# A change to a kernel

A Trainium2 kernel in Tile. Each change is traced through the code before it is run; then its result is given, and at the end why.

## The inputs

From the reference program:

~~~python
D_MODEL = 1024
BATCH = 1
SEQ = 256
DEPTH = 2
GRID_W = 64
CTX_LEN = 256
N_Q_HEADS = 8
N_KV_HEADS = 2
GQA_GROUP = N_Q_HEADS // N_KV_HEADS
HEAD_DIM = 64
ATTN_W = N_Q_HEADS * HEAD_DIM
KV_W = N_KV_HEADS * HEAD_DIM
ROPE_THETA = 10000.0
Q_BLOCK = 128
ATTN_SCALE = HEAD_DIM ** -0.5
CHUNK = 128
SG_GROUPS = 4
SG_GROUP_W = 128
SG_W = SG_GROUPS * SG_GROUP_W
FT_GROUPS = 4
FT_GROUP_W = 128
FT_W = FT_GROUPS * FT_GROUP_W
N_BRANCH = 3
BRANCH_W = 512
OFF_Q = 0
OFF_K = OFF_Q + ATTN_W
OFF_V = OFF_K + KV_W
OFF_U = OFF_V + KV_W
OFF_SGV = OFF_U + SG_W
OFF_FT = OFF_SGV + SG_W
OFF_GATE = OFF_FT + FT_W
IN_W = OFF_GATE + N_BRANCH * D_MODEL
D_FF = 2816
N_EXPERTS = 8
TOP_K = 2
D_FF_EXPERT = 3584
N_DENSE = (DEPTH + 1) // 2
N_MOE = DEPTH // 2
DEEPNORM_ALPHA = (2 * DEPTH) ** 0.25
DEEPNORM_BETA = (8 * DEPTH) ** -0.25
LN_EPS = 1e-6
RMS_EPS = 1e-6
kernel_name = "hybrid_gated_attn_sgmlp_fourier_moe_dit"
_drawn_inputs = setup_inputs
def setup_inputs(seed: int = 0) -> dict:
    key = jax.random.key(seed)
    ks = jax.random.split(key, 24)
    def nrm(k, shape, scale):
        return jax.random.normal(k, shape, jnp.float32) * scale
    d = D_MODEL
    col_scale = jnp.ones((IN_W,), jnp.float32).at[OFF_V:OFF_V + KV_W].set(DEEPNORM_BETA)
    return {
        'x': nrm(ks[0], (BATCH, SEQ, d), 1.0),
        'c': nrm(ks[1], (BATCH, d), 1.0),
        'ctx': nrm(ks[2], (BATCH, CTX_LEN, d), 1.0),
        'c_ctx': nrm(ks[3], (d,), 1.0),
        'w_mod': nrm(ks[4], (DEPTH, d, 6 * d), d ** -0.5),
        'b_mod': nrm(ks[5], (DEPTH, 6 * d), 0.02),
        'w_in': nrm(ks[6], (DEPTH, d, IN_W), d ** -0.5) * col_scale,
        'q_norm': 1.0 + nrm(ks[7], (DEPTH, HEAD_DIM), 0.02),
        'k_norm': 1.0 + nrm(ks[8], (DEPTH, HEAD_DIM), 0.02),
        'sg_w': nrm(ks[9], (DEPTH, SG_GROUPS, CHUNK, CHUNK), CHUNK ** -0.5),
        'sg_b': 1.0 + nrm(ks[10], (DEPTH, SG_GROUPS, CHUNK), 0.02),
        'w_branch': nrm(ks[11], (DEPTH, N_BRANCH, BRANCH_W, d), BRANCH_W ** -0.5),
        'w_out': nrm(ks[12], (DEPTH, d, d), d ** -0.5 * DEEPNORM_BETA),
        'ln1_g': 1.0 + nrm(ks[13], (DEPTH, d), 0.02),
        'ln1_b': nrm(ks[14], (DEPTH, d), 0.02),
        'ln2_g': 1.0 + nrm(ks[15], (DEPTH, d), 0.02),
        'ln2_b': nrm(ks[16], (DEPTH, d), 0.02),
        'ffn_w_gate': nrm(ks[17], (N_DENSE, d, D_FF), d ** -0.5),
        'ffn_w_up': nrm(ks[18], (N_DENSE, d, D_FF), d ** -0.5 * DEEPNORM_BETA),
        'ffn_w_down': nrm(ks[19], (N_DENSE, D_FF, d), D_FF ** -0.5 * DEEPNORM_BETA),
        'router': nrm(ks[20], (N_MOE, d, N_EXPERTS), d ** -0.5),
        'exp_w_gate': nrm(ks[21], (N_MOE, N_EXPERTS, d, D_FF_EXPERT), d ** -0.5),
        'exp_w_up': nrm(ks[22], (N_MOE, N_EXPERTS, d, D_FF_EXPERT), d ** -0.5 * DEEPNORM_BETA),
        'exp_w_down': nrm(ks[23], (N_MOE, N_EXPERTS, D_FF_EXPERT, d), D_FF_EXPERT ** -0.5 * DEEPNORM_BETA),
    }
def setup_inputs(seed=0):
    import zlib
    import numpy as np
    out = dict(_drawn_inputs(seed))
    spreads = {}
    factors = {'ctx': 8.0, 'b_mod': 3.443, 'q_norm': 38.826, 'k_norm': 38.886, 'sg_b': 24.69}
    for name, (base, spread) in spreads.items():
        noise = np.random.default_rng([zlib.crc32(name.encode()), seed]).standard_normal(out[name].shape)
        drawn = base * np.exp(spread * noise) if base else spread * noise
        out[name] = __import__('jax').numpy.asarray(drawn.astype(out[name].dtype))
    for name, factor in factors.items():
        out[name] = (out[name] * factor).astype(out[name].dtype)
    return out
~~~

## The kernel

This version passes the check below. Parts that the changes do not touch are left out, as marked.

~~~python
from collections import deque
from contextlib import ExitStack, contextmanager
from itertools import islice
import concourse.bass as bass
import concourse.tile as tile
from concourse import mybir
from concourse.bass import ds
F32 = mybir.dt.float32
F32R = mybir.dt.float32r
BF = mybir.dt.bfloat16
I32 = mybir.dt.int32
AF = mybir.ActivationFunctionType
OP = mybir.AluOpType
AX = mybir.AxisListType
# ... lines 15 to 20 left out
ALPHA = 4.0 ** 0.25
DEPTH = 2
STATIC_PAIRS = 4
MAX_PAIRS = 6
# ... lines 25 to 31 left out
U_FT, U_SGV, U_U, U_Q, U_KV, U_GATE = 0, 2, 4, 6, 8, 9
# ... lines 33 to 49 left out
        self.kind, self.flat, self.aT, self.sums, self.work, self.done = kind, {}, {}, None, {}, 0
        self.shared = self.py = None
        self.small = (False, kind == 'mixed')
# ... lines 53 to 59 left out
class Side:
    def __init__(self, gen):
        self.gen, self.done, self.result = gen, False, None
    def step(self):
        if not self.done:
            try:
                next(self.gen)
            except StopIteration as e:
                self.done, self.result = True, e.value
def ahead(gen, n):
    q = deque()
    for item in gen:
        q.append(item)
        if len(q) > n:
            yield q.popleft()
    yield from q
def mixer_units(l, s):
    inu = lambda u, n=512: [(('w_inu', l, u + i), n) for i in range(n // 256)]
    one = lambda u: [(('w_inu', l, u), 512)]
    P = one(U_FT) + one(U_SGV) + one(U_FT + 1) + one(U_SGV + 1) + inu(U_U) + inu(U_Q)
    if s == 'L':
        P += inu(U_KV, 256) * 2
    gate = lambda n, hh: inu(U_GATE + (n * 2 + hh) * 2)
    branch = lambda n, hh: [(('w_branchu', l, n, hh), 512)]
    for n in (2, 1):
        for hh in range(2):
# ... lines 86 to 93 left out
class Net:
    def __init__(self, ctx, tc, I, O):
        self.tc, self.nc, self.I, self.O = tc, tc.nc, I, O
# ... lines 97 to 109 left out
    def t4(self, shape, dt=F32):
        return self.t4p.tile(shape, dt, name="t4", tag="t4")
    def t2(self, shape, dt=F32):
        return self.t2p.tile(shape, dt, name="t2", tag="t2")
# ... lines 114 to 119 left out
    def sm(self, shape, dt=F32):
        return self.smp.tile(shape, dt, name="sm", tag="sm")
    def mmps(self, shape=(128, 512), dt=F32):
        return self.ps.tile(list(shape), dt, name="mm", tag="mm")
    def sdps(self, shape=(128, 512), dt=F32):
        return self.sd.tile(list(shape), dt, name="sd", tag="sd")
    def trps(self, shape=(128, 4, 128), dt=F32):
        return self.pt.tile(list(shape), dt, name="tr", tag="tr")
    def act_tiles(self, act, t4=None):
        t4 = t4 or self.t4
        act.h.append(t4([128, 4, 256], F32R))
        act.l.append(t4([128, 4, 256], F32R))
    def spawn(self, gen, queue=None):
        w = Side(gen)
        (self.side if queue is None else queue).append(w)
        return w
# ... lines 136 to 143 left out
    def need(self, w):
        while not w.done:
            w.step()
        return w.result
# ... lines 148 to 167 left out
    def split(self, hi, lo, src):
        self.nc.scalar.activation(hi, src, AF.Copy)
        self.nc.vector.tensor_sub(lo, src, hi.bitcast(F32))
# ... lines 171 to 216 left out
    def stats_by_sum(self, x, sums):
        nc = self.nc
        nmu, ss = self.sm([128, 1]), self.sm([128, 1])
        if sums.shape[1] == 2:
            nc.vector.tensor_scalar(nmu, sums[:, 0:1], sums[:, 1:2], -1.0 / D, op0=OP.add, op1=OP.mult)
        else:
            nc.vector.tensor_scalar_mul(nmu, sums, -1.0 / D)
        sq = self.t2([128, D], BF)
        nc.scalar.activation(sq, x, AF.Square, bias=nmu, accum_out=ss)
        nc.vector.tensor_scalar_mul(ss, ss, 1.0 / D)
        return nmu, self.rstd(ss, 1)
# ... lines 228 to 242 left out
    def row(self, src, r=None):
        r = self.t4([128, 1024]) if r is None else r
        self.nc.sync.dma_start(r, src.partition_broadcast(128))
        return r
    def gate_row(self, l, which, s, a=None):
# ... lines 248 to 254 left out
    def setup(self):
        nc, I, c = self.nc, self.I, self.const
# ... lines 257 to 282 left out
    def mix_consts(self):
        nc, I, c = self.nc, self.I, self.mixc
# ... lines 285 to 300 left out
        self.V = c.tile([128, 4, 2, 2, 64], F32R, name="V")
        self.sgw = [c.tile([128, 4, 128], F32R, name=f"sg{i}") for i in range(2)]
    def layer_consts(self, l):
        nc, I, c = self.nc, self.I, self.mixc
# ... lines 305 to 322 left out
    def g_mod(self, l, g, acc=None, load=None):
        nc, I = self.nc, self.I
        acc = acc() if acc else self.mmps()
        ws = [load(I['w_modu'][l, g, u]) for u in range(4)] if load else None
        for u in range(4):
            w = ws[u] if load else self.load(I['w_modu'][l, g, u], 512)
# ... lines 329 to 334 left out
        m = self.t2([128, 512])
        if g in (2, 5):
            bias = self.t2([128, 512])
            nc.gpsimd.memset(bias, 0.0)
            for j in range(2):
                nc.sync.dma_start(bias[32 * j:32 * j + 2, :], I['b_mod'][l, MOD_GROUPS[g][j]].partition_broadcast(2))
# ... lines 341 to 347 left out
        nc.scalar.activation(m, acc, AF.Copy)
# ... lines 349 to 353 left out
        tmp = self.sm([128, 2, 2, 4])
# ... lines 355 to 358 left out
    def g_mod_sums(self, l, g):
        nc, I = self.nc, self.I
        acc = self.modp.tile([128, 1024], F32, name="ma", tag="ma")
        def add(u, w):
            for p in range(2):
# ... lines 364 to 366 left out
                if kt == 0:
                    nc.vector.tensor_scalar(acc, v, c, None, op0=OP.mult)
                else:
                    nc.vector.scalar_tensor_tensor(acc, v, c, acc, op0=OP.mult, op1=OP.add)
        w = None
        for u in range(5):
            if u:
                add(u - 1, w)
            w = self.load(I['w_modu'][l, g, u], 512) if u < 4 else None
# ... lines 376 to 380 left out
        m = self.t2([128, 512])
        if g in (2, 5):
            bias = self.t2([128, 512])
            nc.gpsimd.memset(bias, 0.0)
            for j in range(2):
                nc.sync.dma_start(bias[32 * j:32 * j + 1, :], I['b_mod'][l, MOD_GROUPS[g][j]].partition_broadcast(1))
# ... lines 387 to 393 left out
        nc.scalar.activation(m, ps, AF.Copy)
# ... lines 395 to 402 left out
    def mod_col(self, l, s, which, kt):
        mc = self.mc[l, 3 * which + kt // 4]
        si = 0 if s == 'L' else 1
        return mc[:, si, 1, kt % 4:kt % 4 + 1], mc[:, si, 0, kt % 4:kt % 4 + 1]
    def g_norm(self, xs):
        xn = []
        for b in range(2):
            t = self.t4([128, 1024])
            self.normed(t, xs[b])
            xn.append(t)
            yield
        return xn
    def x_turned(self, xn, kt2):
        p = self.trps([128, 2, 256])
        for m in range(2):
            for b in range(2):
# ... lines 419 to 437 stand in the diff
                self.split_halves(act.h[-1][:, o, 128:256], t[:, :, 128:256])
            else:
                self.split(act.h[-1][:, o, :], act.l[-1][:, o, :], t)
            yield
        return act
    def split_halves(self, out, src):
        o = out.rearrange("p n (i a t) -> p n i a t", a=2, t=64)
        s = src if len(src.shape) == 4 else src.rearrange("p n (i a t) -> p n i a t", a=2, t=64)[:, :, :, 0, :]
        self.nc.scalar.activation(o[:, :, :, 0, :], s, AF.Copy)
        self.nc.vector.tensor_sub(o[:, :, :, 1, :], s, o[:, :, :, 0, :].bitcast(F32))
    def modulate(self, works, l, s, which, queue=None):
        def g():
            yield from self.after(works)
            xn = yield from self.g_norm(self.x[s])
            return (yield from self.g_modulate(Act(), lambda k: self.x_turned(xn, k), l, s, which))
        return self.spawn(g(), queue)
    def zcols(self, l, act, u, n=512):
        ps = [self.mmps((128, n)) for _ in range(2)]
        nu = n // 256
        self.linear(act, [('w_inu', l, u + i) for i in range(nu)], n, list(enumerate(ps)))
        return ps
    def headnorm(self, z, nh, out, w, blk):
        nc = self.nc
        sq = self.t2([128, nh, 64])
        nc.scalar.activation(sq, z, AF.Square)
        ss = self.sm([128, nh])
        nc.vector.tensor_reduce(ss, sq, op=OP.add, axis=AX.X)
        nc.vector.tensor_scalar_mul(ss, ss, 1.0 / 64)
        r = self.rstd(ss, nh)
        zn = self.t2([128, nh, 64])
        nc.vector.tensor_mul(zn, z, r[:, :, None].to_broadcast([128, nh, 64]))
        if blk is None:
# ... lines 470 to 480 left out
    def kv(self, l, act, s):
# ... lines 482 to 484 left out
        for b in range(2):
            z = self.u2([128, 128])
            nc.scalar.activation(z, ps[b][:, 0:128], AF.Copy)
# ... lines 488 to 490 left out
            self.split(vh, vl, v)
            zs.append(z)
        def chain():
            for b in range(2):
                kb = b if s == 'C' else 2 + b
                k = self.t2([128, 2, 64])
                self.headnorm(zs[b].rearrange("p (h d) -> p h d", d=64), 2, k, 'k', None if s == 'C' else b)
                yield
                ks = self.t2([128, 2, 2, 128], F32R)
                nc.scalar.activation(ks[:, :, 0, 0:64], k, AF.Copy)
                nc.scalar.activation(ks[:, :, 0, 64:128], k, AF.Copy)
# ... lines 502 to 508 left out
                for i in range(2):
                    nc.scalar.activation(self.kT[i][:, :, kb * 128:(kb + 1) * 128], p[:, i].bitcast(F32), AF.Copy)
                yield
        return self.spawn(chain())
    def qproj(self, l, act, s):
# ... lines 514 to 516 left out
        for b in range(2):
            z = self.u2([128, 8, 64])
            nc.scalar.activation(z, ps[b].rearrange("p (h d) -> p h d", d=64), AF.Copy)
            zs.append(z)
        def chain():
            qT = [self.t4([128, 4, 256], F32R) for _ in range(2)]
            for b in range(2):
                q = self.t2([128, 8, 64])
# ... lines 525 to 527 left out
                for i in range(2):
                    qs = self.t2([128, 4, 128], F32R)
                    self.split(qs[:, :, 0:64], qs[:, :, 64:128], q[:, 4 * i:4 * i + 4, :])
# ... lines 531 to 534 left out
                    nc.scalar.activation(qT[i][:, :, b * 128:(b + 1) * 128], p.bitcast(F32), AF.Copy)
                    yield
            return qT
        return self.spawn(chain())
    def g_attention(self, s, sq, skv):
        nc = self.nc
        yield from self.after([sq] + skv)
# ... lines 542 to 546 left out
        P, pT = {}, {}
# ... lines 548 to 586 left out
        py = None
        for k in range(len(seq) + 2):
# ... lines 589 to 593 left out
            if k >= 2 and k % 2 == 1:
                h = (k - 3) // 2
                if h % 2 == 0:
                    py = self.trps([128, 2, 256])
# ... lines 598 to 633 left out
    def g_transposed(self, act, src, n, scale=1.0, c0=0):
# ... lines 635 to 692 left out
    def merge(self, l, y, n, hh, ts, acc, first, mid=None):
# ... lines 694 to 706 left out
    def residual_half(self, x, hh, p, gate, alpha, sums=None):
# ... lines 708 to 720 left out
    def finish(self, s, psums, rows, alpha=ALPHA, queue=None):
# ... lines 722 to 731 left out
    def mixer(self, l, s, act, kv_c=None, early=None):
        nc, I = self.nc, self.I
# ... lines 734 to 770 left out
        for hh in range(2):
            ts = self.gates(l, act, 2, hh)
            self.merge(l, self.need(sft), 2, hh, ts, acc, True)
        for hh in range(2):
# ... lines 775 to 780 left out
        rows = self.post_rows(l, s, 0)
        for hh in range(2):
# ... lines 783 to 803 left out
    def ffn(self, sL, sC):
        nc, I = self.nc, self.I
# ... lines 806 to 848 left out
        def down(p):
            for hh in range(2):
                ps = [self.mmps() for _ in range(4)]
                for k in range(2):
                    self.linear(aT, [('ffnu', 22 + 4 * p + 2 * hh + k)], 512, list(enumerate(ps)), k0=4 * k,
                                first=k == 0, last=k == 1)
                for i, s in enumerate('LC'):
                    for b in range(2):
                        self.residual_half(self.x[s][b], hh, ps[2 * i + b], rows[s], ALPHA if p == 0 else 1.0)
            aT.h.clear()
            aT.l.clear()
# ... lines 860 to 864 left out
        rows = {s: self.gate_row(0, 1, s, self.g4([128, 1024])) for s in 'LC'}
# ... lines 866 to 891 left out
    def moe_consts(self):
        nc, I, c = self.nc, self.I, self.moec
# ... lines 894 to 898 left out
        it = ld('iota', [128, 5, 128])
# ... lines 900 to 905 left out
        self.before = ld('before', [128, 2, 8, 8])
        self.gms = c.tile([128, STATIC_PAIRS + 1, 2, 2], F32, name="gms")
        t = self.t2([128, 128])
        nc.sync.dma_start(t, I['tri'])
        nc.vector.tensor_copy(self.tri, t)
    def last_out(self, aT, rows, ps, w):
        nc = self.nc
        x = self.x['L']
        st = [self.sm([128, 2, 6]) for _ in range(2)]
# ... lines 915 to 917 left out
        def res(b, hh):
            self.residual_half(x[b], hh, ps[b][hh], rows[0], ALPHA)
            nc.vector.bn_stats(st[b][:, hh, :], x[b][:, hh * 512:(hh + 1) * 512])
        def post(b):
            for _ in self.g_post(x[b], *rows[1:], st=st[b]):
# ... lines 923 to 926 left out
        def turn(b, xn):
            f = self.t4([128, 8, 128])
            for kt4 in (0, 4):
# ... lines 930 to 932 left out
                for i in range(4):
                    sc, sh = self.mod_col(1, 'L', 1, kt4 + i)
                    if b == 0 or i % 2:
                        a = nc.scalar.activation(f[:, kt4 + i, :], p[:, i, :], AF.Identity, bias=sh, scale=sc)
                    else:
                        v = nc.vector.tensor_scalar(f[:, kt4 + i, :], p[:, i, :], sc, sh, op0=OP.mult, op1=OP.add)
# ... lines 939 to 958 left out
        with self.tc.issue_after(last.ins):
            nc.scalar.activation(self.xs[0][0], xn0, AF.Copy)
# ... lines 961 to 966 left out
    def route(self, logits):
        nc, c = self.nc, self.moec
        V = nc.vector
        L = c.tile([128, 2, 8], F32, name="L")
# ... lines 971 to 973 left out
        cmp = self.t2([128, 2, 8, 16])
# ... lines 975 to 978 left out
        V.tensor_reduce(rank, cmp, op=OP.add, axis=AX.X)
        M = c.tile([128, 2, 8], BF, name="Msel")
        V.tensor_scalar(M, rank, 1.5, None, op0=OP.is_lt)
# ... lines 982 to 988 left out
        two, n = self.sm([128, 8]), self.sm([128, 8])
        V.tensor_scalar(two, p[:, 16:24], 128.5, None, op0=OP.is_gt)
        V.scalar_tensor_tensor(n, p[:, 16:24], 0.5, two, op0=OP.is_gt, op1=OP.add)
        key = self.sm([128, 8])
        V.scalar_tensor_tensor(key, p[:, 16:24], 8.0, self.iota_e[:, 0, :], op0=OP.mult, op1=OP.subtract)
        t = self.t2([128, 8, 8])
# ... lines 995 to 997 left out
        ib = self.sm([128, 8])
        V.tensor_reduce(ib, t, op=OP.add, axis=AX.X)
        d, a, b = (self.t2([128, 12, 8]) for _ in range(3))
# ... lines 1001 to 1003 left out
        V.scalar_tensor_tensor(a, d, 0.0, a, op0=OP.is_ge, op1=OP.mult)
        V.tensor_mul(b, a, self.iota_e[:, 0:1, :].to_broadcast([128, 12, 8]))
        ef = self.sm([128, 6, 2])
        V.tensor_reduce(ef.rearrange("p a b -> p (a b)"), b, op=OP.add, axis=AX.X)
        self.ei = c.tile([128, 2, 6], I32, name="ei")
        V.tensor_copy(self.ei, ef.rearrange("p a b -> p b a"))
        valid = self.sm([128, 6, 2])
        V.tensor_reduce(valid.rearrange("p a b -> p (a b)"), a, op=OP.add, axis=AX.X)
        ld = self.sm([128, 6])
# ... lines 1013 to 1023 stand in the diff
        V.scalar_tensor_tensor(gid, ib[:, None, :].to_broadcast([128, 2, 8]), 128.0,
                               p[:, 0:16].rearrange("p (b e) -> p b e", b=2), op0=OP.mult, op1=OP.add)
        for k in range(2):
            t = self.t2([128, 2, 8])
            V.scalar_tensor_tensor(t, rank, float(k), gid, op0=OP.is_equal, op1=OP.mult)
            V.tensor_reduce(self.gms[:, 0, k, :], t, op=OP.add, axis=AX.X)
        return L, rank, valid
    def choices(self, L, rank, valid, j0):
        nc, c = self.nc, self.moec
        V = nc.vector
        np_ = self.sm([128, 1])
        V.tensor_reduce(np_, valid[:, :, 0], op=OP.add, axis=AX.X)
        V.tensor_scalar_max(self.npairs, np_, float(STATIC_PAIRS))
        ms = self.sm([128, 2, 2])
        for k in range(2):
            t = self.sm([128, 2, 8])
            V.scalar_tensor_tensor(t, rank, float(k), L, op0=OP.is_equal, op1=OP.mult)
            V.tensor_reduce(ms[:, k, :], t, op=OP.add, axis=AX.X)
        d = self.sm([128, 2])
        V.tensor_sub(d, ms[:, 1, :], ms[:, 0, :])
        ex = self.sm([128, 2])
        nc.scalar.activation(ex, d, AF.Exp)
        V.tensor_scalar_add(d, ex, 1.0)
        V.reciprocal(self.gate[:, 0, :], d)
        V.tensor_mul(self.gate[:, 1, :], ex, self.gate[:, 0, :])
        for j in set(range(1, STATIC_PAIRS + 1)) - {j0}:
            V.tensor_scalar_add(self.gms[:, j], self.gms[:, 0], -256.0 * j)
    def long(self, shape, dt):
        if self.nlong == self.longs:
# ... lines 1053 to 1059 stand in the diff
        for b in range(2):
            t = self.t2([128, 2, 128])
            nc.vector.tensor_scalar(t, iota, gm[:, 0, b:b + 1], None, op0=OP.is_equal)
            g = self.gp.tile([128, 256], F32R, name="G", tag="G", bufs=4)
            nc.vector.scalar_tensor_tensor(g.rearrange("p (a t) -> p a t", a=2), iota, gm[:, 1, b:b + 1], t,
                                           op0=OP.is_equal, op1=OP.add)
            G.append(g)
        n = 128 if kind == 'tiny' else 256
        def gathered(kt2):
            p = self.trps([128, 2, n])
            for m in range(2):
                c = slice((2 * kt2 + m) * 128, (2 * kt2 + m + 1) * 128)
                for b in range(2):
                    for i in range(2):
                        nc.tensor.matmul(p[:, m, :], self.xs[b][i][:, c], G[b][:, :n], start=b + i == 0,
                                         stop=b + i == 2)
            return p
        if kind == 'tiny':
            act = self.t4([128, 8, 128])
            for kt2 in range(4):
                self.modulated(act[:, 2 * kt2:2 * kt2 + 2, :], gathered(kt2), 1, 'L', 1, kt2)
# ... lines 1081 to 1087 stand in the diff
        V = nc.vector
        p = self.trps([128, 2, 256], F32R)
        for i in range(2):
            for b in range(2):
                nc.tensor.transpose(p[:, i, b * 128:(b + 1) * 128], G[b][:, i * 128:(i + 1) * 128], self.identr)
        GT = self.gp.tile([128, 2, 256], F32R, name="GT", tag="GT")
        nc.scalar.activation(GT, p.bitcast(F32), AF.Copy)
        yield
        ge = [self.sm([128, 4]) for _ in range(3)]
        for i in range(3):
            V.tensor_scalar(ge[i], gm.rearrange("p k b -> p (k b)"), 128.0 * i, None, op0=OP.is_ge)
        gc = self.sm([128, 2, 2])
        for i in range(2):
            t = self.sm([128, 4])
            V.tensor_sub(t, ge[i], ge[i + 1])
            V.tensor_mul(t, t, self.gate.rearrange("p k b -> p (k b)"))
# ... lines 1104 to 1108 left out
        gate = self.gp.tile([128, 2], F32, name="gslot", tag="gslot")
        if tiny:
# ... lines 1111 to 1115 left out
            for i in range(2):
                s = slice(64 * i, 64 * i + 64)
                V.tensor_reduce(gate[s, 0:1], p[s, i, :], op=OP.add, axis=AX.X)
            yield
            return GT, gate
        for i in range(2):
            for b in range(2):
                nc.tensor.matmul(p[:, i, :], G[b][:, i * 128:(i + 1) * 128], gs[:, i, b, :], start=b == 0, stop=b == 1)
        V.tensor_reduce(gate, p, op=OP.add, axis=AX.X)
        yield
        return GT, gate
    def scatter(self, ys, GT, alpha, b, hh, sums=None):
        p = self.mmps()
# ... lines 1129 to 1139 stand in the diff
            for b in range(2):
                self.scatter(ys, GT, alpha, b, hh)
                yield
# ... lines 1143 to 1153 stand in the diff
            for hh in range(2):
                s = slice(hh * 512, (hh + 1) * 512)
                nc.vector.scalar_tensor_tensor(y[:, s], self.x['L'][b][:, s], nmu, g[:, s], op0=OP.add, op1=OP.mult)
            for hh in range(2):
                s = slice(hh * 512, (hh + 1) * 512)
                nc.vector.scalar_tensor_tensor(y[:, s], y[:, s], r, beta[:, s], op0=OP.mult, op1=OP.add)
                nc.sync.dma_start(self.O['out'][0, b * 128:(b + 1) * 128, s], y[:, s])
            yield
    def pair_regs(self, j):
        nc = self.nc
        jj = slice(j, j + 1) if isinstance(j, int) else ds(j, 1)
        ex = [nc.sync.value_load(self.ei[0:1, i, jj], min_val=0, max_val=NE - 1) for i in range(2)]
        return ex, {k: getattr(nc, k).value_load(self.ldb[0:1, jj], min_val=0, max_val=1)
                    for k in ('sync', 'scalar', 'vector')}
    def expert_halves(self, plan, one=None, tiny=()):
        nc = self.nc
        regs = {} if one is None else {0: ([one], None)}
        singles = deque(u for j, u in plan if j == 0) if one is not None else ()
        kept = {}
        def parts(u, rs, rv=None):
            n = 512 if u < 56 else 1024
            hi = self.hip.tile([128, 1024 // n, n], F32R, name="hi", tag="hi")
            lo = self.lop.tile([128, 1024 // n, n], F32R, name="lo", tag="lo")
            hf, lf = (a.rearrange("p a n -> p (a n)") for a in (hi, lo))
            nc.scalar.activation(hf, rs, AF.Copy)
            nc.vector.tensor_sub(lf, rs if rv is None else rv, hf.bitcast(F32))
            return hi, lo
        for j, u in plan:
            key = j if isinstance(j, int) else 'loop'
            if key not in regs:
                regs[key] = self.pair_regs(j)
            ex, ldb = regs[key]
            if one is not None and j == 0:
                if u not in kept:
                    raw = self.rawp.tile([128, 2, 1024], F32, name="rp", tag="rp")
                    us = [singles.popleft() for _ in range(min(2, len(singles)))]
                    assert us[0] == u
                    for i, v in enumerate(us):
                        nc.sync.dma_start(raw[:, i, :], self.I['expu'][ds(ex[0], 1), v].squeeze(0))
                    kept.update((v, raw[:, i, :]) for i, v in enumerate(us))
                hi, lo = parts(u, kept.pop(u))
                yield 0, hi, lo
                yield 1, hi, lo
                continue
            raw = self.rawp.tile([128, 2, 1024], F32, name="rp", tag="rp")
            for i in range(2):
                nc.sync.dma_start(raw[:, i, :], self.I['expu'][ds(ex[i], 1), u].squeeze(0),
                                  **({'cond': ldb['sync']} if i and j not in tiny else {}))
            if j in tiny:
                yield from ((i, raw[:, i, :], None) for i in range(2))
                continue
            yield 0, *parts(u, raw[:, 0, :])
            yield 1, *parts(u, *(raw[:, ds(ldb[k], 1), :].squeeze(1) for k in ('scalar', 'vector')))
    def gate_up_one(self, P, c):
        nc = self.nc
        gs = []
        for w in range(2):
            z = [self.mmps((128, 2, 256)) for _ in range(2)]
            for k in range(0, 8, 2):
                yield
                for i, hi, lo in islice(self.stream, 2):
                    for t in (2 * i, 2 * i + 1):
                        out = z[i][:, t % 2, :]
                        for m in range(2):
# ... lines 1218 to 1220 left out
                            for q, (a, p) in enumerate(((wh, 0), (wh, 1), (wl, 0))):
                                nc.tensor.matmul(out, a, x[p], start=kt + q + t % 2 == 0, stop=kt + q + t % 2 == 10)
                    self.tick()
            for g in range(2):
                if w == 0:
                    t = self.u2([128, 2, 256])
                    nc.scalar.activation(t, z[g], AF.Silu)
                    gs.append(t)
                else:
                    nc.vector.tensor_mul(gs[g], gs[g], z[g])
        P.aT[c] = act = Act()
        self.act_tiles(act)
        def split():
            for g in range(2):
                self.split(act.h[0][:, 2 * g:2 * g + 2, :], act.l[0][:, 2 * g:2 * g + 2, :], gs[g])
                if g == 0:
                    yield
        P.flat[c] = self.spawn_first(split())
    def gate_up(self, P, c):
        nc = self.nc
        zs = []
        for w in range(2):
            z = [self.mmps() for _ in range(2)]
            zs.append(z)
            for k in range(0, 8, 2):
                yield
                for i, hi, lo in islice(self.stream, 2):
                    for m in range(2):
                        self.mm3(z[i], P.act.parts(k + m, i), (hi[:, m, :], lo[:, m, :]), k + m == 0, k + m == 7)
                    self.tick()
            if w == 0:
                gs = []
                for i in range(2):
                    t = self.u2([128, 512])
                    nc.scalar.activation(t, z[i], AF.Silu)
                    gs.append(t)
        for i in range(2):
            nc.vector.tensor_mul(gs[i], gs[i], zs[1][i])
        P.flat[c] = self.spawn_first(self.g_turned(gs))
# ... lines 1260 to 1273 left out
    def gate_up_mixed(self, P, c):
# ... lines 1275 to 1282 left out
        def gate(z):
# ... lines 1284 to 1318 left out
    def gate_up_tiny(self, P, c):
# ... lines 1320 to 1341 left out
        def turned(out):
# ... lines 1343 to 1345 left out
            nc.scalar.activation(out, p, AF.Copy)
            yield
        P.aT[c] = P.shared
        P.flat[c] = self.spawn_first(turned(P.shared[:, c % 4]))
    def down_tiny(self, P, cs):
        if P.py is None:
            P.py = self.mmps()
        for c in cs:
            for k in range(4):
                yield
                if k == 0:
                    self.need(P.flat.pop(c))
                    t = P.aT.pop(c)[:, c % 4]
                h, q = divmod(k, 2)
                raws = [r for _, r, _ in islice(self.stream, 2)]
                for i in range(2):
                    x = t[:, q, 64 * i + 32 * h:64 * i + 32 * h + 32]
                    for hh in range(2):
                        o = 64 * i + 32 * hh
                        self.nc.tensor.matmul(P.py[o:o + 32, :], x, raws[i][:, hh * 512:(hh + 1) * 512],
# ... lines 1366 to 1368 left out
        return P.py
    def g_turned(self, gs):
        t = self.t4([128, 4, 256])
        for b in range(2):
# ... lines 1373 to 1375 left out
            self.nc.scalar.activation(t[:, :, b * 128:(b + 1) * 128], p, AF.Copy)
# ... lines 1377 to 1379 left out
    def g_parts(self, P, c):
        a = self.need(P.flat.pop(c))
        if P.kind == 'mixed':
            t = self.t4([128, 2, 4, 128], F32R)
            self.split(t[:, 0], t[:, 1], a[0])
            P.aT[c] = Mixed(t, a[1])
            return
        P.aT[c] = act = Act()
        self.act_tiles(act)
        for o in (0, 2):
            self.split(act.h[0][:, o:o + 2, :], act.l[0][:, o:o + 2, :], a[:, o:o + 2, :])
            if o == 0:
                yield
    def down(self, P, cs, last=False):
        py = [[self.mmps() for _ in range(2)] for _ in range(2)]
        parts = {}
        def prepare(c):
            parts[c] = self.spawn_first(self.g_parts(P, c) if P.kind in ('whole', 'mixed') else
                                        self.after([P.flat.pop(c)]))
        prepare(cs[0])
        for n, c in enumerate(cs):
            for k in range(4):
                yield
                if k == 0:
                    self.need(parts[c])
                    if n + 1 < len(cs):
                        prepare(cs[n + 1])
                    act = P.aT.pop(c)
                split = last and c == cs[-1] and k >= 2
                if split and k == 3:
                    continue
                units = list(islice(self.stream, 4)) if split else islice(self.stream, 2)
                for hs in ((0,), (1,)) if split else ((0, 1),):
                    for m, (i, hi, lo) in enumerate(units):
                        kt = k + m // 2
                        for hh in hs:
                            s = slice(hh * 512, (hh + 1) * 512)
                            x, w = act.parts(kt, i), (hi[:, 0, s], lo[:, 0, s])
                            first, end = n == 0 and kt == 0, c == cs[-1] and kt == 3
                            self.mm_item(P, i, py[i][hh], x, w, first, end)
                        self.tick()
        return py
    def partial(self, P, py):
        nc = self.nc
        if P.kind == 'tiny':
            return
        first = P.sums is None
        if first:
            P.sums = [self.t4([128, 1024]) for _ in range(2)]
        for i in range(2):
            for hh in range(2):
                s = P.sums[i][:, hh * 512:(hh + 1) * 512]
                if first:
                    nc.scalar.activation(s, py[i][hh], AF.Copy)
                else:
                    nc.vector.tensor_add(s, s, py[i][hh])
    def weighed(self, P, py):
# ... lines 1437 to 1446 stand in the diff
        ys = {}
        for hh in range(2):
            for i in range(2):
                y = self.t4([128, 2, 512], F32R)
                yh, yl = y[:, 0, :], y[:, 1, :]
                v = py[i][hh] if P.sums is None else P.sums[i][:, hh * 512:(hh + 1) * 512]
                nc.scalar.activation(yh, v, AF.Copy, scale=gate[:, i:i + 1])
                nc.vector.scalar_tensor_tensor(yl, v, gate[:, i:i + 1], yh.bitcast(F32),
                                               op0=OP.mult, op1=OP.subtract)
                ys[i, hh] = (yh, yl)
        return ys, GT
    def start_pair(self, prep, gm, kind='whole'):
        P = Pair(kind)
        P.act, G = self.need(prep)
        P.gates = self.spawn(self.g_pair_gates(gm, G, kind == 'tiny'))
        return P
    def moe(self, logits):
        nc, c = self.nc, self.moec
        gms = self.gms
        routed = self.route(logits)
# ... lines 1467 to 1472 stand in the diff
        kind = nc.values_load(self.kind[0:1, 0:1], min_val=0, max_val=3)
        with self.tc.If(kind < 1) as cmp:
            with self.tc.block(schedule_with_timeline_sim=True), self.weight_pools(5, 5, 0):
                self.experts(routed, SCHEDULE[0], first, True)
        with cmp.Else():
            with self.tc.If(kind < 2) as cmp2:
                with self.tc.block(schedule_with_timeline_sim=True), self.weight_pools(5, 4, 3):
                    self.experts(routed, SCHEDULE[1], first)
# ... lines 1481 to 1498 stand in the diff
            pool = lambda name, bufs: ctx.enter_context(self.tc.tile_pool(name=name, bufs=bufs))
            self.rawp, self.hip, self.lop = pool("rawp", raw), pool("whi", split), pool("wlo", split)
# ... lines 1501 to 1506 stand in the diff
        nc, gms = self.nc, self.gms
        kinds = {0: 'whole' if one is None else 'one'}
# ... lines 1509 to 1520 stand in the diff
        self.need(preps[j0])
        self.choices(*routed, j0)
# ... lines 1523 to 1528 stand in the diff
        def units(j, w, cs):
            return [56 + 4 * c + k for c in cs for k in range(4)] if w == 'd' else \
                [8 * c + k for c in cs for k in range(*span[w])]
        def merged(parts):
            us = [units(*p) for p in parts]
            return [(i, u) for _, i, u in sorted(((k + 0.5) / len(v), i, u) for i, v in enumerate(us)
                                                 for k, u in enumerate(v))]
        def up(P, w, cs):
            for c in cs:
                if c not in P.work:
                    P.work[c] = work[P.kind](P, c)
# ... lines 1540 to 1546 left out
        self.stream = ahead(self.expert_halves([(t[i][0], u) for t in steps for i, u in merged(t)], one,
                                               [j for j in kinds if kinds[j] == 'tiny']), 2)
        pairs, sc, alpha = {}, None, ALPHA
        for n, parts in enumerate(order):
            if parts[0][1] == 'p':
                preps[parts[0][0]] = self.spawn(prep(parts[0][0]))
                continue
            last = n == len(order) - 1
            rows = [self.row(self.I[r][1]) for r in ('ln2_g', 'ln2_b')] if last else None
            gens = []
            self.tight = len(parts) > 1 and any(p[1] == 'd' for p in parts)
            for j, w, cs in parts:
                if j not in pairs:
                    pairs[j] = self.start_pair(preps.pop(j), gms[:, j], kinds.get(j, 'whole'))
                tiny = pairs[j].kind == 'tiny'
                g = up(pairs[j], w, cs) if w != 'd' else \
                    self.down_tiny(pairs[j], cs) if tiny else self.down(pairs[j], cs, last)
                next(g)
                gens.append(g)
            for i, _ in merged(parts):
# ... lines 1567 to 1570 left out
                except StopIteration as e:
                    py = e.value
# ... lines 1573 to 1576 left out
                if P.done < 7:
                    self.partial(P, py)
                    continue
                ys, GT = self.weighed(P, py)
                sc = self.spawn(self.g_final(ys, GT, alpha, *rows) if last else self.g_scatter(ys, GT, alpha))
                alpha = 1.0
                del pairs[j], P
        self.need(sc)
        for w in list(self.side) + list(self.slow):
            self.need(w)
        self.side.clear()
        self.slow.clear()
    def run(self, upto=99):
# ... lines 1590 to 1600 left out
        self.stream = ahead(self.halves(mixer_units(0, 'L') + mixer_units(0, 'C') + ffn_units() +
# ... lines 1602 to 1604 left out
        nL = Side(self.g_norm(self.x['L']))
        self.need(nL)
        xT = []
        for kt2 in range(4):
            t = self.t2([128, 2, 256])
            self.nc.scalar.activation(t, self.x_turned(nL.result, kt2), AF.Copy)
            xT.append(t)
        self.need(Side(self.g_mod(0, 0)))
        hL = Act()
        mL = Side(self.g_modulate(hL, lambda k: xT[k], 0, 'L', 0))
# ... lines 1615 to 1621 left out
        modB = Side(self.g_mod(0, 1, self.sdps, load))
        calls = []
        def early():
            calls.append(1)
            if len(calls) == 1:
                modB.step()
                modB.step()
                def rest():
                    self.need(modB)
                    yield
                    self.need(mL)
# ... lines 1633 to 1676 left out
def host_arrays(inputs):
# ... lines 1678 to 1689 left out
    L = cols512(w, 1792) + cols512(w, 1280) + cols512(w, 768) + cols512(w, 0) + [units(w, 0, 8, 512, 256)]
    for n in range(3):
        for hh in range(2):
# ... lines 1693 to 1697 left out
    L = []
# ... lines 1699 to 1702 left out
        for hh in range(2):
# ... lines 1704 to 1750 left out
    it = np.stack([t[0], t[1, :1].repeat(2, 0), t[1]]).reshape(3, 128)
    tiny = np.full((2, 2, 2, 32), -1e6, f)
# ... lines 1753 to 1759 left out
def kernel(**inputs):
# ... lines 1761 to 1765 left out
    I = {k: nc.dram_tensor("in_" + k, a.shape, mybir.dt.from_np(a.dtype), kind="ExternalInput").ap()
# ... lines 1767 to 1773 left out
~~~

## The check

Each version is built for the chip and then run in the instruction-level simulator with its race detector on. The run must end, and the outputs must be finite and agree with the reference within bounds. A version can fail by a data race, a semaphore race, a deadlock, NaN or inf, wrong values, a read of memory that it has not written, or a refusal by the build. The simulator fills memory that was never written with NaN and refuses most reads of bytes that still belong to an earlier tile. Tile gives a tile its slot at its first write; tiles of one tag take their slots in the order in which the code first writes them, while other ready work may be reordered; a deadlock over slots is found when the kernel is built.

## Change 1, to the kernel above

~~~diff
--- before.py
+++ after.py
@@ -419,19 +419,19 @@
                 c = (2 * kt2 + m) * 128
                 self.tr(p[:, m, b * 128:(b + 1) * 128], xn[b][:, c:c + 128])
         return p
-    def modulated(self, t, p, l, s, which, kt2):
+    def modulated(self, t, p, l, s, which, kt2, both=False):
         for m in range(2):
             sc, sh = self.mod_col(l, s, which, 2 * kt2 + m)
-            if m == 0 and not (l and which):
+            if m == 0 and (both or not (l and which)):
                 self.nc.vector.tensor_scalar(t[:, m, :], p[:, m, :], sc, sh, op0=OP.mult, op1=OP.add)
             else:
                 self.nc.scalar.activation(t[:, m, :], p[:, m, :], AF.Identity, bias=sh, scale=sc)
-    def g_modulate(self, act, tiles, l, s, which, t4=None, kind=None):
+    def g_modulate(self, act, tiles, l, s, which, t4=None, kind=None, both=False):
         for kt2 in range(4):
             if kt2 % 2 == 0:
                 self.act_tiles(act, t4)
             t = self.t2([128, 2, 256])
-            self.modulated(t, tiles(kt2), l, s, which, kt2)
+            self.modulated(t, tiles(kt2), l, s, which, kt2, both)
             o = slice(2 * (kt2 % 2), 2 * (kt2 % 2) + 2)
             if kind == 'mixed':
                 self.split(act.h[-1][:, o, 0:128], act.l[-1][:, o, 0:128], t[:, :, 0:128])
@@ -1013,11 +1013,11 @@
         V.tensor_tensor(ld, ef[:, :, 0], ef[:, :, 1], op=OP.not_equal)
         self.ldb = c.tile([128, 6], I32, name="ldb")
         V.tensor_mul(self.ldb, ld, valid[:, :, 1])
-        few, k = self.sm([128, 2, 8]), self.sm([128, 2])
-        for i, most in ((0, 64.5), (1, 32.5)):
+        few, k = self.t2([128, 3, 8]), self.sm([128, 2])
+        for i, most in enumerate((64.5, 32.5, 0.5)):
             V.scalar_tensor_tensor(few[:, i, :], p[:, 16:24], most, a[:, 2 * STATIC_PAIRS - 3 + i, :],
                                    op0=OP.is_gt, op1=OP.mult)
-        V.tensor_reduce(k[:, 0:1], few.rearrange("p a b -> p (a b)"), op=OP.add, axis=AX.X)
+        V.tensor_reduce(k[:, 0:1], few.rearrange("p a b -> p (a b)"), op=OP.max, axis=AX.X)
         self.kind = c.tile([128, 1], I32, name="kind")
         V.scalar_tensor_tensor(self.kind, ld[:, 0:1], 2.0, k[:, 0:1], op0=OP.mult, op1=OP.add)
         gid = self.t2([128, 2, 8])
@@ -1053,7 +1053,7 @@
             return self.t4(shape, dt)
         self.nlong += 1
         return self.longp.tile(shape, dt, name="long", tag="long", bufs=self.longs)
-    def g_pair_prep(self, gm, t4=None, kind='whole'):
+    def g_pair_prep(self, gm, t4=None, kind='whole', both=False):
         nc = self.nc
         iota = self.iota[kind]
         G = []
@@ -1081,7 +1081,7 @@
                 yield
             return act, G
         act = Act()
-        yield from self.g_modulate(act, gathered, 1, 'L', 1, t4, kind)
+        yield from self.g_modulate(act, gathered, 1, 'L', 1, t4, kind, both)
         return act, G
     def g_pair_gates(self, gm, G, tiny=False):
         nc = self.nc
@@ -1129,11 +1129,14 @@
         if 'tiny' in ys:
             for k in range(2):
                 self.nc.tensor.matmul(p, GT[:, hh, b * 128:(b + 1) * 128], ys['tiny'][k], start=k == 0, stop=k == 1)
-        else:
-            for i in range(2):
-                for k in range(2):
-                    self.nc.tensor.matmul(p, GT[:, i, b * 128:(b + 1) * 128], ys[i, hh][k],
-                                          start=i + k == 0, stop=i + k == 2)
+            x = self.x['L'][b][:, hh * 512:(hh + 1) * 512]
+            self.nc.vector.scalar_tensor_tensor(x, x, alpha, p, op0=OP.mult, op1=OP.add,
+                                                **({} if sums is None else {'accum_out': sums[:, hh:hh + 1]}))
+            return
+        for i in range(2):
+            for k in range(2):
+                self.nc.tensor.matmul(p, GT[:, i, b * 128:(b + 1) * 128], ys[i, hh][k],
+                                      start=i + k == 0, stop=i + k == 2)
         self.residual_half(self.x['L'][b], hh, p, self.m5, alpha, sums)
     def g_scatter(self, ys, GT, alpha):
         for hh in range(2):
@@ -1143,11 +1146,19 @@
     def g_final(self, ys, GT, alpha, g, beta):
         nc = self.nc
         sums = [self.sm([128, 2]) for _ in range(2)]
-        for hh in range(2):
+        if 'tiny' in ys:
+            nm = []
             for b in range(2):
-                self.scatter(ys, GT, alpha, b, hh, sums[b])
-            yield
-        nm = [self.stats_by_sum(self.x['L'][b], sums[b]) for b in range(2)]
+                for hh in range(2):
+                    self.scatter(ys, GT, alpha, b, hh, sums[b])
+                nm.append(self.stats_by_sum(self.x['L'][b], sums[b]))
+                yield
+        else:
+            for hh in range(2):
+                for b in range(2):
+                    self.scatter(ys, GT, alpha, b, hh, sums[b])
+                yield
+            nm = [self.stats_by_sum(self.x['L'][b], sums[b]) for b in range(2)]
         for b in range(2):
             nmu, r = nm[b]
             y = self.t4([128, 1024])
@@ -1437,10 +1448,9 @@
         nc = self.nc
         GT, gate = self.need(P.gates)
         if P.kind == 'tiny':
-            y = self.t4([128, 2, 512], F32R)
-            nc.scalar.activation(y[:, 0, :], py, AF.Copy, scale=gate[:, 0:1])
-            nc.vector.scalar_tensor_tensor(y[:, 1, :], py, gate[:, 0:1], y[:, 0, :].bitcast(F32),
-                                           op0=OP.mult, op1=OP.subtract)
+            y, t = self.t4([128, 2, 512], F32R), self.t2([128, 512])
+            nc.vector.scalar_tensor_tensor(t, py, gate[:, 0:1], self.m5t, op0=OP.mult, op1=OP.mult)
+            self.split(y[:, 0, :], y[:, 1, :], t)
             return {'tiny': (y[:, 0, :], y[:, 1, :])}, GT
         if P.sums is not None:
             self.partial(P, py)
@@ -1467,6 +1477,7 @@
         self.npairs = c.tile([128, 1], I32, name="npairs")
         self.gate = c.tile([128, 2, 2], F32, name="gate")
         self.m5 = c.tile([128, 1024], F32, name="m5")
+        g = c.tile([128, 2, 2], F32, name="gidv")
         first = nc.sync.value_load(self.ei[0:1, 0, 0:1], min_val=0, max_val=NE - 1)
         for p in reversed(self.psum):
             p.__exit__(None, None, None)
@@ -1481,18 +1492,18 @@
             with cmp2.Else():
                 with self.tc.block(schedule_with_timeline_sim=True), self.weight_pools(5, 4, 0):
                     self.experts(routed, SCHEDULE[2])
-        g = c.tile([128, 2, 2], F32, name="gidv")
-        nc.vector.tensor_copy(g, gms[:, STATIC_PAIRS])
-        n = nc.values_load(self.npairs[0:1, 0:1], min_val=STATIC_PAIRS, max_val=MAX_PAIRS)
-        with self.weight_pools(5, 4, 0), self.tc.For_i(STATIC_PAIRS, n) as it:
-            self.stream = ahead(self.expert_halves([(it, u) for u in range(84)]), 2)
-            P = self.start_pair(self.spawn(self.g_pair_prep(g)), g)
-            for x in range(7):
-                deque(self.gate_up(P, x), 0)
-            rows = [self.row(self.I[r][1]) for r in ('ln2_g', 'ln2_b')]
-            ys, GT = self.weighed(P, self.need(Side(self.down(P, list(range(7)), True))))
-            self.need(self.spawn(self.g_final(ys, GT, 1.0, *rows)))
-            nc.vector.tensor_scalar_add(g, g, -256.0)
+        with self.tc.If(kind > 0):
+            nc.vector.tensor_copy(g, gms[:, STATIC_PAIRS])
+            n = nc.values_load(self.npairs[0:1, 0:1], min_val=STATIC_PAIRS, max_val=MAX_PAIRS)
+            with self.weight_pools(5, 4, 0), self.tc.For_i(STATIC_PAIRS, n) as it:
+                self.stream = ahead(self.expert_halves([(it, u) for u in range(84)]), 2)
+                P = self.start_pair(self.spawn(self.g_pair_prep(g)), g)
+                for x in range(7):
+                    deque(self.gate_up(P, x), 0)
+                rows = [self.row(self.I[r][1]) for r in ('ln2_g', 'ln2_b')]
+                ys, GT = self.weighed(P, self.need(Side(self.down(P, list(range(7)), True))))
+                self.need(self.spawn(self.g_final(ys, GT, 1.0, *rows)))
+                nc.vector.tensor_scalar_add(g, g, -256.0)
     @contextmanager
     def weight_pools(self, raw, split, long):
         with ExitStack() as ctx:
@@ -1501,6 +1512,7 @@
             self.ps, self.pt = (ctx.enter_context(self.tc.tile_pool(name=n, bufs=b, space=bass.MemoryType.PSUM))
                                 for n, b in (("ps", 6), ("pt", 2)))
             self.tight = False
+            self.tinyp = None if long else pool("tinyp", 1)
             self.longp, self.nlong, self.longs = pool("long", 1) if long else None, 0, long
             yield
     def experts(self, routed, schedule, one=None, small=False):
@@ -1509,12 +1521,12 @@
         if small:
             kinds.update({STATIC_PAIRS - 2: 'mixed', STATIC_PAIRS - 1: 'tiny'})
         work = {'whole': self.gate_up, 'one': self.gate_up_one, 'mixed': self.gate_up_mixed, 'tiny': self.gate_up_tiny}
-        def prep(j):
-            kind = kinds.get(j, 'whole')
-            return self.g_pair_prep(gms[:, j], None if j else self.long, 'whole' if kind == 'one' else kind)
         order = [[('abcd'.index(w[0]), w[1], [int(x) for x in w[2:]]) for w in t.split('+')]
                  for t in schedule.split()]
         j0 = order[0][0][0]
+        def prep(j):
+            kind = kinds.get(j, 'whole')
+            return self.g_pair_prep(gms[:, j], None if j else self.long, 'whole' if kind == 'one' else kind, j == j0)
         if j0:
             nc.vector.tensor_scalar_add(gms[:, j0], gms[:, 0], -256.0 * j0)
         preps = {j0: Side(prep(j0))}
@@ -1523,6 +1535,12 @@
         def m5():
             self.gate_row(1, 1, 'L', self.m5)
             yield
+            if small:
+                self.m5t = self.tinyp.tile([128, 512], F32, name="m5t", tag="m5t")
+                for k in range(4):
+                    s = slice(32 * k, 32 * k + 32)
+                    nc.scalar.activation(self.m5t[s], self.m5[s, (k % 2) * 512:(k % 2) * 512 + 512], AF.Copy)
+                yield
         self.slow.append(Side(m5()))
         self.rate = 1.0
         span = {'u': (0, 8), 'g': (0, 4), 'h': (4, 8)}
~~~

### Trace

1. Hunks, in order.
 - `modulated`, `g_modulate`, `g_pair_prep`: a new flag `both` lets VectorE take m=0 of each PSUM pair.
 - `route`: `few` moves from `sm` [128,2,8] to `t2` [128,3,8], gains the test `p[:, 16:24]` > 0.5 times a[:,7], and is reduced by max.
 - `scatter`: the tiny path ends in its own `scalar_tensor_tensor` on x and returns.
 - `g_final`: the tiny path runs b outermost, with the statistics after each b.
 - `weighed`: the tiny path multiplies by gate and `m5t` into a `t2` tile, then splits.
 - `moe`: `g` is made earlier, and the pair loop sits under `If(kind > 0)`.
 - `weight_pools`: a pool `tinyp`. `experts`: `prep` moves below `j0`, and `m5()` fills `m5t` when `small`.

2. `both`. For l=1, which=1 the old test `not (l and which)` was false, so ScalarE took both m. Now at m=0 VectorE computes `p*sc + sh` with two [128,1] fp32 pointers. One tensor input is PSUM `p`, and the output is an SBUF `t2` tile. ScalarE's form is `scale*in + bias`, the same value. Could the two engines collide on the bank of `p`? m=0 and m=1 of [128,2,256] fp32 are 1 KiB halves of one 2 KiB bank, and both engines read it. The Trainium skill's PSUM page counts two engines reading one bank × quadrant as a collision, but Tile serializes any same-bank pair of engines within a tensor. The l=0 calls have this very mix. Closed by that tracking.

3. `prep` as a closure. `preps = {j0: Side(prep(j0))}` follows both the definition and `j0`, so `j == j0` resolves. The tiny kind calls `modulated` without `both`, whose default exists.

4. `few` indices. `2 * STATIC_PAIRS - 3 + i` gives 5, 6, 7, all below 12. The thresholds are 64.5, 32.5 and 0.5. All 24 elements of `few` are written before the max reads them. Each element is 0 or 1, so k is 0 or 1. Formerly k could be 2, giving kind 2 with ld=0; now that case is kind 1, and branch 1 runs pair 0 as 'one', which ld=0 permits, with the others whole. With ld=1, kind is 2 or 3, inside `max_val=3`, and goes to the last branch.

5. Is `few` safe in `t2`? `d, a, b` are three `t2` tiles. Before `few`, b's last printed read is the reduction into `ef`, and a's last reads are `valid` and the `few` lines themselves. Tile releases a tile only after all its accessors, so `few` cannot take a's slot while it is needed. d and b need nothing from `few`, and `gid` comes after it. No wait cycle appears in the printed lines; the bufs of `t2p` are left out. `p[:, 16:24]` is the only operand that could be in PSUM, so legality is unchanged.

6. `If(kind > 0)`: may work be skipped wrongly? kind 0 means ld[0]=0 and no load in slots 5, 6, 7 above its bound. The slots are filled contiguously through `ib`, and slot 7 is empty, so slots 8 to 11 are empty too. Pairs 4 and 5 are therefore invalid, npairs is max(count, 4) = 4, and the loop from 4 to 4 had no trips. Skipping loses nothing. Without the third test a split expert plus seven singles would fill 9 slots; `0.5` is what closes this.

7. Does the loop under kind ≥ 1 have its inputs? `gms[:, STATIC_PAIRS]` is written in `choices`, whose set is {1..4} minus j0, or by the `if j0` line when j0=4, which 'abcd' excludes. `npairs` is written in `choices` in every branch. `g` is now created outside and first written inside the If, as `npairs` and `gate` are created outside and written inside branches. The name `gidv` stays single in its pool, and its 16 bytes were already counted. `kind` is a value loaded on the engines, so every engine takes the same side of the branch and the loop's barriers are met by all or none. `Else` still follows its If directly.

8. `m5t` layout. `down_tiny` puts slot i, half hh in rows `o = 64 * i + 32 * hh`, that is k=2i+hh. `m5t[s]` for k=0: rows 0-31 from m5 columns 0:512; k=1: rows 32-63 from 512:1024; k=2: rows 64-95 from 0:512; k=3: rows 96-127 from 512:1024. `(k % 2)` equals hh for each. `m5` multiplies token rows in `residual_half`, so it is the same row on all partitions; rows 32k hold the right values. All 128 rows and 512 columns are written.

9. Algebra. Before: x = alpha*x + m5*(GTᵀ(gate*y)). Now gate*y*m5t goes in before the matmul. `GT[:, hh, ...]` picks rows of half hh, and m5 depends on column alone, so it commutes with the row selection. Rounding differs only at fp32 level, since the product is still split into hi and lo by `split`. No second m5 multiplication: the branch returns before `residual_half`.

10. Operands in `weighed`: `py` in PSUM, `m5t` in SBUF, gate a pointer. One PSUM tensor, legal. `split` reads `t` and `y[:,0]`, both starting at partition 0. In `scatter`, x is SBUF and p PSUM, in place element by element, output fp32. `accum_out` goes to sums[:, hh]; columns 0 and 1 are both written before `stats_by_sum` reads them with `shape[1] == 2`.

11. Is `m5t` traced before `weighed` reads it? `m5()` sits in `self.slow`; it needs one more step than before. In `experts` a pair reaches `weighed` only with `P.done` at 7, after all its down chunks. The tick code and SCHEDULE are left out, so the margin cannot be counted, but a down pass alone has many ticks and the tiny kind is pair 3. Were the step missing, the attribute would be absent at build.

12. Pool space. Weights (5,5,0): raw 5×8192 = 40960, hi 5×4096 = 20480, lo the same: 81920 bytes; plus `m5t` 2048 = 83968. The (5,4,3) branch: 40960 + 32768 + three long tiles [128,4,256] at 4096 = 12288: 86016. The new sum is 2048 below a configuration that the same surroundings already hold. Where `small` is false, `tinyp` has no tile and no bytes.

13. `g_final` tiny. b=0: hh 0, 1, then statistics; b=1 the same. Could a yield let other work take `sm` slots held by nm? At the end `self.need(sc)` steps only this generator, and `last` is the final order entry. The `sm` calls come in the old order, but the first writes do not: nmu0 and ss0 are now written before sums[1]. The y stage reads nm after both. Non-tiny takes the old loop.

14. Weighing. No printed line shows a fault. The riskiest new access is the `m5t` read in `weighed`, covered by the four slice writes in `m5()` and by P.done reaching 7; the riskiest logic is the skipped loop, closed by the 0.5 test on slot 7. Remaining doubt lies in the unseen tick rate and in a loop nested under an If. The forecast is a pass.

Verdict before the run: it passes the check (chance of passing: 82 in 100).

### Result

The version passed the check.

## Why change 1 passed

A near version deadlocked:

~~~text
DeadlockException: Deadlock detected!
Tile sm_37737 (needed by I-37579, BassTileLoopBlock from kernel.py::1497) is waiting for a slot of tag 'sm' (without tag= or offset=, a tile's tag is its name) of pool 'sm' (bufs=16); only 1 of that tag's slots is held (by sm_10508), but this control-flow block can't start until as many are free as its body uses.
If the tiles on a line above must be live at the same time, raise bufs= for their tag or give some of them another tag.
  line 1786, in kernel: with _tile.TileContext(nc) as tc:
~~~

From that version to this one:

~~~diff
--- before.py
+++ after.py
@@ -1493,4 +1493,5 @@
                 with self.tc.block(schedule_with_timeline_sim=True), self.weight_pools(5, 4, 0):
                     self.experts(routed, SCHEDULE[2])
+        with self.tc.If(kind > 0):
             nc.vector.tensor_copy(g, gms[:, STATIC_PAIRS])
             n = nc.values_load(self.npairs[0:1, 0:1], min_val=STATIC_PAIRS, max_val=MAX_PAIRS)
~~~

The change could most easily have broken at the place of the pair loop. The near version has no `with self.tc.If(kind > 0):`, so `nc.vector.tensor_copy(g, gms[:, STATIC_PAIRS])` and the `For_i` stand at the indentation of `with cmp2.Else():`, inside `with cmp.Else():`. The build then stops: `sm_37737`, needed by a `BassTileLoopBlock`, waits for tag `sm` (`bufs=16`), `sm_10508` holds one slot, and the block cannot start until as many slots are free as its body uses. With 15 free, the body must use all 16.

The holder is likely `valid`, an `sm` tile that `route` makes before the branches and `choices` reads inside them. It stays held while the `cmp.Else()` that uses it is open, and the loop waits inside that same Else. The message names neither the tile's source line nor this release order.

The added line ends the Else and opens a sibling If. The holder, whichever tile it is, can then be released before the loop, as the build that passed shows. The printed body of the If reads `g`, `gms`, `npairs` and `gate`, which come from `c`, and no `sm` tile made outside. In the earlier kernel the loop stood after the whole If/Else. The deciding rule, a block's slots free before it starts, is the message's. The near version gave no program, so nothing reaches a chip.

The trace in hindsight. The forecast was right, but no step closes the risk that the near run shows. Steps 6 and 7 checked the moved loop for skipped work, for its inputs and for barriers. Neither asked which `sm` tiles are still held when a loop nested in a control-flow block starts; step 14 left "a loop nested under an If" as an open doubt. The pass settles that for the build, and settles that `m5t` exists before `weighed`. Step 6 rests on left-out lines for "filled contiguously through `ib`", and step 11 on a guess about ticks; step 5 lacked the bufs of `t2p`. The recounts hold: slots 5, 6 and 7, 83968 against 86016 bytes, and the row map of `m5t`.

To carry over. When a Tile loop is moved into or between control-flow blocks, list the pool tiles made outside the enclosing block and used within it, and check that each tag of which the loop body uses no tile made outside the loop, as `sm` here, still has as many free slots as the loop body uses when the loop starts.
